# A change to a kernel

A Trainium2 kernel in raw Bass. Each change is traced through the code before it is run; then its result is given, and at the end why.

## The inputs

From the reference program:

~~~python
D_MODEL = 1024
BATCH = 1
SEQ = 128
DEPTH = 2
DEC_BATCH = 1
DEC_SEQ = 512
PAST_LEN = 128
GRID_W = 64
N_MIXERS = 2
N_MLA_LAYERS = (DEPTH + 1) // 2
N_NAT_LAYERS = DEPTH // 2
MLA_HEADS = 16
MLA_NOPE_DIM = 64
MLA_ROPE_DIM = 32
MLA_V_DIM = 64
MLA_Q_LORA = 384
MLA_KV_LORA = 256
MLA_IN_DIM = MLA_Q_LORA + MLA_KV_LORA + MLA_ROPE_DIM
MLA_SCALE = (MLA_NOPE_DIM + MLA_ROPE_DIM) ** -0.5
ROPE_THETA = 10000.0
NAT_HEADS = 16
NAT_HEAD_DIM = D_MODEL // NAT_HEADS
NAT_SCALE = NAT_HEAD_DIM ** -0.5
WIN_H = 8
WIN_W = 16
Q_COLS = WIN_W
K_COLS = 2 * WIN_W
N_COL_BLOCKS = GRID_W // Q_COLS
N_EXPERTS = 16
N_GROUPS = 4
EXPERTS_PER_GROUP = N_EXPERTS // N_GROUPS
TOPK_GROUPS = 1
TOP_K = 2
D_EXPERT = 256
Q_BLOCK = 128
NORM_EPS = 1e-6
NEG_INF = -1e30
kernel_name = 'hybrid_mla_natten_grouped_moe_diffusion_step'
~~~

The reference program's inputs, by name, type and shape:

~~~text
x_prompt: float32 [1, 128, 1024]
x_sample: float32 [1, 512, 1024]
cache_mla_ckv: float32 [1, 1, 128, 256]
cache_mla_krope: float32 [1, 1, 128, 32]
cache_nat_k: float32 [1, 1, 128, 16, 64]
cache_nat_v: float32 [1, 1, 128, 16, 64]
c: float32 [1, 1024]
c_ctx: float32 [1024]
w_ada: float32 [2, 1024, 6144]
b_ada: float32 [2, 6144]
norm_mix: float32 [2, 1024]
norm_ffn: float32 [2, 1024]
norm_final: float32 [1024]
mla_w_in: float32 [1, 1024, 672]
mla_q_norm: float32 [1, 384]
mla_w_uq: float32 [1, 384, 1536]
mla_kv_norm: float32 [1, 256]
mla_w_ukv: float32 [1, 256, 2048]
mla_w_o: float32 [1, 1024, 1024]
nat_w_qkv: float32 [1, 1024, 3072]
nat_rpb: float32 [1, 16, 15, 31]
nat_w_o: float32 [1, 1024, 1024]
w_router: float32 [1024, 16]
router_bias: float32 [16]
moe_w_gate: float32 [2, 16, 1024, 256]
moe_w_up: float32 [2, 16, 1024, 256]
moe_w_down: float32 [2, 16, 256, 1024]
~~~

## The kernel

This version passes the check below. Parts that the changes do not touch are left out, as marked.

~~~python
from contextlib import ExitStack
import numpy as np
import concourse.bass as bass
from concourse import mybir
F32 = mybir.dt.float32
I32 = mybir.dt.int32
U32 = mybir.dt.uint32
ALU = mybir.AluOpType
ACT = mybir.ActivationFunctionType
AXX = mybir.AxisListType.X
P = 128
D = 1024
KD = D // P
NT = 5
CTX = 4
TOK = NT * P
DEPTH = 2
# ... lines 18 to 35 left out
MAXT = E + XTILES
TILES = MAXT + 2
STAT = E - 1
# ... lines 39 to 65 left out
        at = C_MASK + n * LOCAL
# ... lines 67 to 89 left out
def build(nc, a, o):
    with ExitStack() as ctx:
# ... lines 92 to 96 left out
        X = sb("resid", NT * D)
        W = sb("weights", 3 * 4096)
        HT = sb("ht", KD * TOK)
        R = sb("rows", 6 * D)
# ... lines 101 to 105 left out
        adab = sb("ada_bias", 2 * P)
        latG = sb("latG", QL + KVL)
        st = sb("stats", 160)
        rt = sb("route", 1340 + 96)
        rti = sb("slot_of", 6 * NT, P, U32)
        rtx = sb("tiles", 32, 1, I32)
        wrt = sb("wrouter", KD * E)
        info = sb("info", 30)
        PS = ctx.enter_context(nc.psum_tensor("PS", [P, 8 * 512], F32))
        mod = modT[:, :].rearrange("p (x c k) -> p x c k", x=2, c=2)
        ident = const[:, C_ID:C_ID + P]
        ones = const[:, C_ONE:C_ONE + 1].to_broadcast([P, P])
        tri = const[:, C_TRI:C_TRI + P]
        def x_(t):
            return X[:, t * D:(t + 1) * D]
# ... lines 121 to 127 stand in the diff
            assert off + n <= 20480
            v = BIG[:, off:off + n]
            return v if k is None else v.rearrange("p (k n) -> p k n", k=k)
        def bank(b, n=512, at=0):
            return PS[:, b * 512 + at:b * 512 + at + n]
        hT = HT[:, :].rearrange("p (k t) -> p k t", k=KD)
        OT = hT
        HB = [big(7296 + i * D, D) for i in range(NT)]
        HM = [big(5120 + i * D, D) for i in range(NT)]
        tmpw = [big(13824 + i * 512, 512) for i in range(2)]
        lat = big(7680, NT * IN_DIM, NT)
        q = big(0, 7680, NT)
        kTh = [big(7680 + i * 768, 768) for i in range(4)]
        qTh = [big(10752 + i * 640, 640) for i in range(4)]
        mv = big(13824, 6144, 6)
        krw = big(19968, 192, 6)
        cqT = R[:, 0:1920].rearrange("p (k t) -> p k t", k=3)
        ckvT = R[:, 1920:3456].rearrange("p (k t) -> p k t", k=2)
        Pm = [[R[:, 3456 + (2 * i + j) * 640:3456 + (2 * i + j + 1) * 640] for j in range(2)] for i in range(2)]
        PTm = [R[:, 0:1280], rt[:, 0:1280]]
        ckc = R[:, 5376:5632]
# ... lines 149 to 157 left out
        biasb = [R[:, i * 1152:(i + 1) * 1152].rearrange("p (v k) -> p v k", v=3) for i in range(4)]
        Pn = [[W[:, 4096 + (2 * i + j) * 384:4096 + (2 * i + j + 1) * 384] for j in range(2)] for i in range(3)]
        PTn = [[W[:, 6400 + (2 * i + j) * 384:6400 + (2 * i + j + 1) * 384] for j in range(2)] for i in range(2)]
# ... lines 161 to 164 left out
        actT = big(13312, DE, 2)
        yb = [big(13568 + i * D, D) for i in range(2)]
        grow = big(512, D)
        last_tok = big(1536, 15)
        moved_tok = big(1552, 13)
        last = big(1568, 26).rearrange("p (x n) -> p x n", x=2)
        moved = big(1600, 22).rearrange("p (x n) -> p x n", x=2)
        first_tok = big(1632, 1)
        tok_at, gate_at = info[:, 0:STAT], info[:, STAT:2 * STAT]
# ... lines 174 to 188 left out
        GU = [big(2304, 4096), big(15616, 4096), W[:, 0:4096], W[:, 4096:8192], HT[:, 0:4096]]
        DN = [W[:, 8192:10240], W[:, 10240:12288], R[:, 0:2048], R[:, 2048:4096]]
        gfin = HT[:, 4096:4096 + D]
# ... lines 192 to 199 left out
        NORMS = ("m0", "f0", "m1", "f1", "fin")
        n_sd, n_rs, n_ha, n_hd, n_tr, n_ta, n_td = (sem(f"norm_{n}") for n in (
            "sqrt", "rstd", "scaled", "h_dve", "transposed", "hT_act", "hT_dve"))
        n_st = sem("norm_stored")
        STORED = ("f0", "f1", "fin")
        def stored(norm):
            return 16 * NT * (2, 4, 5)[STORED.index(norm)]
        def upto(norm, tiles):
            return NORMS.index(norm) * NT + tiles
        def hcol(norm, tiles):
            return upto(norm, tiles) + (3 if norm != "m0" else 0)
        def plain(norm, tiles):
            return ("m0", "m1", "fin").index(norm) * NT + tiles
        def hrow(norm, tiles):
            return STORED.index(norm) * NT + tiles
# ... lines 215 to 217 left out
        m_mm, m_b, m_cp, m_st, m_tr, m_md = (sem(f"ada_{n}") for n in ("products", "bias_in", "rows", "stored", "transposed", "columns"))
# ... lines 219 to 243 left out
        rr_lt, rr_lc, rr_lg, rr_sg, rr_m, rr_cnt, rr_tot, rr_tab, rr_hot, rr_info = (sem(n) for n in (
            "logitsT_parts", "logitsT_copied", "logits", "scores", "choice", "ranks", "choices_summed", "tile_table", "first_slots", "first_info"))
        u_in = [sem(f"expert_gateup_in{i}") for i in range(5)]
        d_in = [sem(f"expert_down_in{i}") for i in range(4)]
        DNS = (4, 4, 3, 3)
        e_gw, e_dw, e_gi, e_ys = ([[sem(f"moe{l}_{n}{i}") for i in range(2)] for l in range(DEPTH)] for n in (
            "gateup_in", "down_in", "rows_in", "y_stored"))
        e_tab, e_next = ([sem(f"moe{l}_{n}") for l in range(DEPTH)] for n in ("tables_ready", "last_tiles_moved"))
        c_in = [sem(f"x_back{t}") for t in range(NT)]
        (e_tr, e_ta, e_td, e_gu, e_sg, e_ga, e_ac, e_at, e_ae, e_dn, e_gr, e_yd) = (
            [sem(f"moe{l}_{n}") for l in range(DEPTH)] for n in (
                "rowsT", "rowsT_act", "rowsT_dve", "gateup", "sigmoid", "silu", "acts", "actsT", "actsT_sbuf",
                "down", "gate_rows", "y_rows"))
        s_out = sem("outputs")
        e_gate = sem("gather_may_start")
# ... lines 259 to 268 stand in the diff
            return i if i < 4 else i - 8
        def row_rank(i):
            return i - 4 if i < 12 else i - 8
        def ada_bank(i):
            return 2 if 12 <= i < 16 else 3 if 4 <= i < 12 else 6 + i % 2
        def ada_out_at(i):
            return ada_bank(i) * 512 + (128 if 4 <= i < 12 else 0)
        def mod_at(i):
            return 2 * 512 + P if i >= 12 else 4 * 512 + i % 2 * P
        def source(what, l, j):
            return a["ada"][l, j] if what == "ada" else a["ukv"] if what == "ukv" else a[what][j]
        def w_rank(g, n):
            every = SLOTS_[0] + SLOTS_[1]
            at = n + g * len(SLOTS_[0])
            return every[:at].count(every[at])
        def w_slot(what, l=0, j=0):
            g = 0 if (what, l, j) in LOADS[0] else 1
            n = LOADS[g].index((what, l, j))
            return SLOTS_[g][n], w_rank(g, n)
        def w_wait(eng, what, l=0, j=0):
            slot, r = w_slot(what, l, j)
            eng.wait_ge(w_in[slot], 16 * (r + 1))
            return slot
        block = ctx.enter_context(nc.Block())
        @block.sync
        def _(sp):
            sp.dma_start(vecs[0:16, :], a["cond"]).then_inc(s_vec, 16)
            sp.dma_start(const[:, :], a["const"][:, 0:NCONST]).then_inc(s_const, 16)
            def static_load(g, n):
                if w_rank(g, n):
                    sp.wait_ge(w_used[SLOTS_[g][n]], w_rank(g, n))
                src = source(*LOADS[g][n])
                slot = SLOTS_[g][n]
                if slot == 3:
                    half = src.shape[1] // 2
                    sp.dma_start(R[:, 0:half], src[:, 0:half]).then_inc(w_in[slot], 16)
                    sp.dma_start(R[:, half:2 * half], src[:, half:]).then_inc(w_half, 16)
                else:
                    sp.dma_start(w_place(slot, src.shape[1]), src).then_inc(w_in[slot], 16)
            for n in range(len(LOADS[0])):
                if n == 1:
                    sp.wait_ge(b_in[2], 16)
                static_load(0, n)
                if LOADS[0][n] == ("ada", 1, 0):
# ... lines 313 to 324 left out
            for l in range(DEPTH):
# ... lines 326 to 328 left out
                def load_dn(n):
                    b = n % 4
                    sp.dma_start(DN[b], a["down"][l][n]).then_inc(d_in[b], 16)
                def static_done(slot):
                    return sum(x.count(slot) for x in SLOTS_[:l + 1])
# ... lines 334 to 345 left out
                load_dn(0)
                if l == 0:
                    load_dn(1)
                sp.wait_ge(e_gi[l][1], 16)
                if l == 1:
                    load_dn(1)
                sp.wait_ge(w_used[0], static_done(0))
                load_gu(2)
                sp.wait_ge(e_gi[l][0], 16)
                sp.wait_ge(n_hd, 2 * hrow(f"f{l}", NT))
                load_dn(2)
                if l == 0:
                    sp.wait_ge(w_used[1], static_done(1))
                    load_gu(3)
                load_dn(3)
                sp.wait_ge(rr_lg, NT * (l + 1))
                load_gu(4)
# ... lines 363 to 371 stand in the diff
                    free = sp.value_load(rtx[0:1, bass.ds(i + MAXT, 1)], min_val=11, max_val=21)
                    for j in range(2):
                        dn = sp.value_load(rtx[0:1, bass.ds(i * 2 + (STAT - 1 + j), 1)], min_val=0, max_val=E - 1)
                        gu = sp.value_load(rtx[0:1, bass.ds(i * 2 + (STAT + j), 1)], min_val=0, max_val=E - 1)
                        sp.wait_ge(e_dn[l], free + j)
# ... lines 377 to 392 stand in the diff
                            sp.wait_ge(c_in[NT - 1], 16)
                            for h in range(4):
                                bias_in_head(h)
            sp.wait_ge(s_out, 16 * 3)
            sp.wait_ge(ko_out, 16)
        @block.gpsimd
        def _(pool):
            chain = [0]
            def link(ins):
                chain[0] += 1
                ins.then_inc(s_pool, 1)
                pool.wait_ge(s_pool, chain[0])
            def spread(dst, l, cond, m, sm):
                pool.dma_start(dst, bass.AP(modD.tensor, ((l * 2 + cond) * 48 + m) * P, [[0, P], [1, D]])).then_inc(sm, 16)
            def rows_in(s, l, m):
# ... lines 408 to 432 left out
            for v, (d0, d1) in enumerate(((0, 31), (7, 23))):
                for r in range(ROWS):
                    ins = pool.tensor_scalar(toep[:, v, r, TOEP - 16 - d1:TOEP - 16 - d0, :], rpbr[:, 31 - d1:31 - d0, 7 - r:15 - r], -1.0, None, ALU.mult)
# ... lines 436 to 451 left out
            def rotate(src, dst, t, nh):
# ... lines 453 to 456 left out
                link(pool.tensor_tensor(tm[0], x1, cs, ALU.mult))
                link(pool.tensor_tensor(tm[1], x2, sn, ALU.mult))
                link(pool.tensor_tensor(tm[2], x1, sn, ALU.mult))
                link(pool.tensor_tensor(tm[3], x2, cs, ALU.mult))
# ... lines 461 to 470 left out
            pool.nop().then_inc(l_qr, 1)
# ... lines 472 to 476 left out
            pool.nop().then_inc(l_qr, 1)
# ... lines 478 to 508 left out
            for l in range(DEPTH):
# ... lines 510 to 519 left out
                def rows_of(token, par):
                    pool.indirect_dma_start(gat[par], None, hD[l], bass.IndirectOffsetOnAxis(
                        ap=token.bitcast(U32), axis=0)).then_inc(e_gi[l][par], 16)
                pool.wait_ge(n_st, stored(s))
                pool.wait_ge(n_tr, upto(s, NT))
                pool.wait_ge(rr_info, 2 * l + 1)
                rows_of(first_tok, 1)
                pool.wait_ge(rr_info, 2 * l + 2)
                rows_of(tok_at[:, 2:3], 0)
                def add_rows(token, par):
                    pool.indirect_dma_start(xD[l], bass.IndirectOffsetOnAxis(ap=token.bitcast(U32), axis=0),
                                            yb[par], None, compute_op=ALU.add).then_inc(e_ys[l][par], 16)
                def last_token(n):
                    return last_tok[:, n:n + 1]
                def add_static(n):
                    pool.wait_ge(e_yd[l], n + 1)
                    if n:
                        pool.wait_ge(e_ys[l][(n - 1) % 2], 16 * ((n - 1) // 2 + 1))
                    add_rows(tok_at[:, n:n + 1], n % 2)
                for n in range(3, STAT + 2):
                    if n == STAT:
                        pool.wait_ge(e_tab[l], 1)
                    pool.wait_ge(e_tr[l], n - 1)
                    rows_of(tok_at[:, n:n + 1] if n < STAT else last_token(n - STAT + 3), n % 2)
                    if n >= 4:
                        add_static(n - 4)
                add_static(STAT - 2)
                if l == 1:
                    pool.wait_ge(rr_lg, NT * 2)
                    pool.dma_start(gfin, bass.AP(a["gfin"].tensor, 0, [[0, P], [1, D]])).then_inc(r_ab, 16)
                pool.wait_ge(rr_tab, l + 1)
                trips = pool.value_load(rtx[0:1, 31:32], min_val=1, max_val=5)
                with pool.Fori(0, trips) as i:
                    for par in range(2):
                        pool.wait_ge(e_gi[l][par], i * 16 + 16 * 8)
                        pool.wait_ge(e_ys[l][par], i * 16 + 16 * 7)
                    pool.nop().then_inc(e_gate, 1)
                    pool.tensor_copy(moved_tok, last_tok[:, 2:15]).then_inc(e_next[l], 1)
                    pool.wait_ge(e_next[l], i * 2 + 1)
                    pool.nop().then_inc(e_gate, 1)
                    pool.tensor_copy(last_tok[:, 0:13], moved_tok).then_inc(e_next[l], 1)
# ... lines 561 to 573 stand in the diff
                add_rows(last_token(2), 0)
        @block.tensor
        def _(pe):
            def release(what, l=0, j=0):
                if w_used[w_slot(what, l, j)[0]] is not None:
                    pe.nop().then_inc(w_used[w_slot(what, l, j)[0]], 1)
            def transpose(dst, src, n=P):
                return pe.transpose(dst, src, const[0:n, C_ID:C_ID + n])
            def ada(l, j):
                i = l * 12 + (FRONT.index(j) if l * 12 + j < 4 else j)
                if i >= 2:
                    pe.wait_ge(m_cp, i if 4 <= i <= 16 else i - 1)
                if 13 <= i < 16:
                    pe.wait_ge(m_md, col_rank(i))
                slot = w_wait(pe, "ada", l, j)
                w = w_(slot, KD, 512)
                for k in range(KD):
                    if slot == 3 and k == KD // 2:
                        pe.wait_ge(w_half, 16)
                    for g in range(4):
                        ins = pe.matmul(PS[32 * g:32 * g + 2, ada_out_at(i):ada_out_at(i) + P], condT[:, 2 * k:2 * k + 2],
                                        w[:, k, g * P:(g + 1) * P], start=(k == 0), stop=(k == KD - 1))
                ins.then_inc(m_mm, 1)
                pe.wait_ge(m_mm, i + 1)
                release("ada", l, j)
# ... lines 599 to 660 left out
            def first_rows(l, tiles, halves=(0, 1)):
                for t in tiles:
# ... lines 663 to 705 left out
            ada(0, FRONT[0])
# ... lines 707 to 712 left out
            ada(0, FRONT[1])
            x_transposes("m0", 4)
            mod_transpose(1)
            for p in (2, 3):
                ada(0, FRONT[p])
                mod_transpose(p)
            w = [w_(w_wait(pe, "win", 0, j), KD, 336) for j in range(1)]
            for u, (t, j) in enumerate(WIN):
# ... lines 721 to 725 left out
                if u in (4, 5, 7, 9):
                    lat_transposes((4, 5, 7, 9).index(u))
# ... lines 728 to 836 left out
            for w in range(NW + 2):
                if w < NW:
# ... lines 839 to 847 left out
                    if i == (1 if p else 0):
                        if w:
                            pe.wait_ge(a_ex, 2 * w)
                        ada(0, 4 + p)
# ... lines 852 to 871 left out
            def out_projection(l):
# ... lines 873 to 876 left out
                for t in range(NT):
# ... lines 878 to 903 left out
                    if l == 0 and t < 4:
                        ada(1, t)
# ... lines 906 to 916 left out
                first_rows(l, (NT - 1,)).then_inc(e_tr[l], 1)
                first_tokens(l)
                totals(l)
            def moe(l):
                trips = None
                def rows_T(par, gi):
                    pe.wait_ge(e_gi[l][par], gi)
                    for c in range(KD):
                        ins = transpose(bank(3, P, c * P), gat[par][:, c * P:(c + 1) * P])
                    ins.then_inc(e_tr[l], 1)
                def gateup(b, w_in_, w_ready, rows_ready):
                    pe.wait_ge(w_in_, w_ready)
                    pe.wait_ge(e_ta[l], rows_ready)
                    pe.wait_ge(e_td[l], rows_ready)
                    w = GU[b].rearrange("p (k n) -> p k n", k=KD)
                    for k in range(KD):
                        ins = pe.matmul(bank(0), gatT[:, k, :], w[:, k, :], start=(k == 0), stop=(k == KD - 1))
                    ins.then_inc(e_gu[l], 1)
                def acts_T(ready):
                    pe.wait_ge(e_ac[l], ready)
# ... lines 937 to 943 stand in the diff
                        pe.wait_ge(e_yd[l], free)
# ... lines 945 to 951 stand in the diff
                    if n == 0:
                        tile_tables(l)
                    if n < STAT - 1:
                        rows_T((n + 1) % 2, 16 * (n // 2 + 1))
                    if n:
                        b = (n - 1) % 4
                        down(b, d_in[b], 16 * (DNS[b] * l + (n - 1) // 4 + 1), n, n - 1 or None)
                    acts_T(n + 1)
                pe.wait_ge(rr_tab, l + 1)
                trips = pe.value_load(rtx[0:1, 31:32], min_val=1, max_val=5)
                with pe.Fori(0, trips) as i:
                    rows_T(1, i * 16 + 16 * 8)
                    for j in range(2):
                        gateup(j, e_gw[l][j], i * 16 + 16, i * 2 + (STAT + 1 + j))
                        if j == 0:
# ... lines 967 to 973 stand in the diff
            out_projection(0)
            moe(0)
            def v_unit(u):
# ... lines 977 to 983 stand in the diff
            for u, (t, j) in enumerate(WIN):
                if u == 2:
                    wv.append(w_(w_wait(pe, "qkv", 0, 5), KD, 512))
                pe.wait_ge(n_ta, hcol("m1", t + 1))
                pe.wait_ge(n_td, hcol("m1", t + 1))
# ... lines 989 to 996 stand in the diff
            pe.wait_ge(kc_in, 32)
            for c in range(KD):
                ins = transpose(bank(0, P, c * P), kcr[:, c * P:(c + 1) * P])
            ins.then_inc(kc_tr, 1)
            for n, u in enumerate(QK):
                if n % 4 == 0:
                    w = w_(w_wait(pe, "qkv", 0, u // 4), KD, 512)
                if n == 1:
                    pe.wait_ge(kc_ta, 1)
                    pe.wait_ge(kc_td, 1)
                if n >= 2:
                    pe.wait_ge(qk_ea if n % 2 == 0 else qk_ed, n // 2)
                b = (2, 0)[n % 2]
                m = u % 4
# ... lines 1011 to 1014 left out
                if n % 4 == 3:
                    pe.wait_ge(qk_mm, n + 1)
                    release("qkv", 0, u // 4)
                if n in ADA_QK:
                    ada(1, 8 + ADA_QK.index(n))
# ... lines 1020 to 1089 left out
        def _(act):
# ... lines 1091 to 1095 left out
            def rms(s, t):
                i = NORMS.index(s)
# ... lines 1098 to 1102 left out
            def f_stage(l):
                s = f"f{l}"
                def store(t):
                    act.wait_ge(n_hd, 2 * hrow(s, t + 1))
                    act.dma_start(hD[l][t * P:(t + 1) * P, :], HB[t]).then_inc(n_st, 16)
# ... lines 1108 to 1119 left out
                for t in range(NT):
# ... lines 1121 to 1130 left out
                    act.dma_start(xD[l][t * P:(t + 1) * P, :], x_(t)).then_inc(n_st, 16)
# ... lines 1132 to 1141 left out
            def norm_fin():
                for t in range(NT + 2):
# ... lines 1144 to 1146 left out
                    if t >= 2:
                        v = t - 2
                        act.wait_ge(n_ha, plain("fin", v + 1))
                        act.dma_start(o["y"][v * P:(v + 1) * P, :], HB[v]).then_inc(n_st, 16)
                act.wait_ge(n_st, stored("fin"))
# ... lines 1152 to 1174 left out
            junk = R[:, 5632:5632 + QL]
# ... lines 1176 to 1273 left out
            def moe(l):
                def rows_T(ready, b=3):
                    act.wait_ge(e_tr[l], ready)
                    act.activation(gatT[:, 0:4, :], bank(b).rearrange("p (c n) -> p c n", c=4), ACT.Copy).then_inc(e_ta[l], 1)
                def sigmoid(ready, free):
                    act.wait_ge(e_gu[l], ready)
                    if free is not None:
                        act.wait_ge(e_ga[l], free)
                    act.activation(sig, bank(0, DE), ACT.Sigmoid).then_inc(e_sg[l], 1)
                act.wait_ge(n_st, stored(f"f{l}"))
                rows_T(1, 4)
                for n in range(STAT):
                    sigmoid(n + 1, n or None)
                    if n < STAT - 1:
                        rows_T(n + 2)
                act.wait_ge(rr_tab, l + 1)
                trips = act.value_load(rtx[0:1, 31:32], min_val=1, max_val=5)
                with act.Fori(0, trips) as i:
                    rows_T(i * 2 + (STAT + 1))
                    for j in range(2):
                        sigmoid(i * 2 + (STAT + 1 + j), i * 2 + (STAT + j))
                        if j == 0:
                            rows_T(i * 2 + (STAT + 2))
# ... lines 1297 to 1302 stand in the diff
            moe(0)
            def v_out(u):
                act.wait_ge(g_mm, AT_MM["vproj"] + u + 1)
                t, j = WIN[u]
                act.activation(nv[:, t, j * 512:(j + 1) * 512], bank(4), ACT.Copy).then_inc(g_ea, 1)
            for t in range(NT + 1):
                if t < NT:
                    act.wait_ge(c_in[t], 16)
                    rms("m1", t)
                if t >= 1:
                    v = t - 1
                    act.wait_ge(n_tr, upto("m1", v + 1))
                    for k in range(4):
                        ins = act.activation(hT[:, k, v * P:(v + 1) * P], bank(2 * (v % 2), P, k * P), ACT.Identity,
                                             scale=mod[:, 1, v // CTX, k:k + 1], bias=mod[:, 0, v // CTX, k:k + 1])
                    ins.then_inc(n_ta, 1)
                if t == 3:
                    v_out(0)
            for u in (2, 4, 6, 8):
                v_out(u)
# ... lines 1323 to 1352 left out
        def _(dve):
# ... lines 1354 to 1358 left out
            def tt(dst, x, y, op):
                return dve.tensor_tensor(dst, x, y, op)
            def rstd(s, t):
                i = NORMS.index(s)
# ... lines 1363 to 1365 left out
            def norm_fin():
                i = NORMS.index("fin")
                rs = st[:, 50 + 5 * i:55 + 5 * i]
                for t in range(NT):
# ... lines 1370 to 1373 left out
                    dve.scalar_tensor_tensor(out=HB[t], in0=x_(t), scalar=rs[:, t:t + 1], in1=gfin, op0=ALU.mult, op1=ALU.mult).then_inc(n_ha, 1)
            def mod_copy(i):
                dve.wait_ge(m_mm, i + 1)
# ... lines 1377 to 1381 left out
            def mod_columns(i):
# ... lines 1383 to 1389 left out
                ins = tt(dst, src, vecT[:, at + 4 * j:at + 4 * j + 4].unsqueeze(1).to_broadcast([P, 2, 4]), ALU.add)
                if j >= 2:
                    link(ins)
                    gain = vecT[:, at + 16 + k0:at + 20 + k0].unsqueeze(1).to_broadcast([P, 2, 4])
                    ins = dve.scalar_tensor_tensor(out=dst, in0=dst, scalar=1.0, in1=gain, op0=ALU.add, op1=ALU.mult)
                ins.then_inc(m_md, 1)
            def ada_rows(i):
                dve.wait_ge(m_mm, i + 1)
# ... lines 1398 to 1402 left out
                ins = tt(modrow[:, :], PS[:, ada_out_at(i):ada_out_at(i) + P], adab[:, 0:P], ALU.add)
                if i % 12 in (8, 9):
                    link(ins)
                    ins = dve.scalar_tensor_tensor(out=modrow[:, :], in0=modrow[:, :], scalar=1.0, in1=adab[:, P:2 * P], op0=ALU.add, op1=ALU.mult)
# ... lines 1407 to 1413 left out
            tt(condT[:, :].rearrange("p (k c) -> p c k", c=2), vecT[:, 0:16].rearrange("p (c k) -> p c k", c=2),
               st[:, 144:160].rearrange("p (c k) -> p c k", c=2), ALU.mult).then_inc(s_cond, 1)
            def x_scaled(t):
                rstd("m0", t)
                dve.wait_ge(n_rs, t + 1)
                dve.tensor_scalar(HB[t], x_(t), st[:, 50 + t:51 + t], None, ALU.mult).then_inc(n_ha, 1)
# ... lines 1420 to 1422 left out
            def modulated(ks):
                for c0, c1 in ((0, 256), (256, 512), (512, 640)):
                    for k in ks:
                        c = c0 // 512
                        h = hT[:, k, c0:c1]
                        ins = dve.tensor_scalar(h, h, mod[:, 1, c, k:k + 1], mod[:, 0, c, k:k + 1], ALU.mult, ALU.add)
# ... lines 1429 to 1463 left out
            def lat_norm(t):
# ... lines 1465 to 1471 left out
                for (c0, c1), i in (((0, QL), at), ((QL, QL + KVL), at + 1)):
                    dve.scalar_tensor_tensor(out=lat[:, t, c0:c1], in0=lat[:, t, c0:c1], scalar=st[:, i:i + 1],
                                             in1=latG[:, c0:c1], op0=ALU.mult, op1=ALU.mult).then_inc(l_n, 1)
# ... lines 1475 to 1477 left out
            def q_store(u):
                dve.wait_ge(g_mm, AT_MM["uq"] + u + 1)
                n, t = divmod(u, NT)
                dve.tensor_scalar(q[:, t, n * 384:(n + 1) * 384], bank(5, 384), MLA_SCALE, None, ALU.mult).then_inc(g_ed, 1)
# ... lines 1482 to 1527 left out
            def o_out(l, w):
# ... lines 1529 to 1532 left out
                tt(ot, ot, PS[:, RB:RB + P], ALU.mult).then_inc(a_o, 1)
# ... lines 1534 to 1557 left out
            def tables_out(l):
                dve.wait_ge(rr_cnt, 8 * l + 8)
                spare = const[:, C_SPARE:C_SPARE + 1]
                toks, gates = bank(6, TILES), bank(6, TILES, TILES)
                dve.tensor_scalar(tok_at.bitcast(U32), toks[:, 0:STAT], spare, 2048.0, ALU.min, ALU.add).then_inc(rr_info, 1)
                link(dve.tensor_copy(gate_at, gates[:, 0:STAT]))
                for at in (last_tok[:, 2:15], last[:, 0]):
                    dve.tensor_scalar(at.bitcast(U32), toks[:, STAT - 1:], spare, 2048.0, ALU.min, ALU.add)
                dve.tensor_copy(last[:, 1], gates[:, STAT - 1:]).then_inc(e_tab[l], 1)
            def f_stage(l):
                s = f"f{l}"
                i = NORMS.index(s)
# ... lines 1570 to 1581 left out
                ext, base = (rt[:, 1000 + 16 * n:1016 + 16 * n] for n in range(2))
# ... lines 1583 to 1589 left out
                def x_half(t, j):
                    u = 2 * t + j
                    dve.wait_ge(g_mm, AT_MM[f"wo{l}"] + u + 1)
                    tt(tmpw[j], bank(4 + j), row(4 + t // CTX)[:, j * 512:(j + 1) * 512], ALU.mult).then_inc(g_ed, 1)
                    dve.wait_ge(g_ed, AT_ED[f"wo{l}"] + u + 1)
                    xs = x_(t)[:, j * 512:(j + 1) * 512]
                    ins = tt(xs, xs, tmpw[j], ALU.add)
                    if j == 1:
                        ins.then_inc(x_rdy, 1)
                def h_rows(t):
# ... lines 1600 to 1603 left out
                    for j in range(2):
                        n = slice(j * 512, (j + 1) * 512)
                        link(dve.scalar_tensor_tensor(out=HB[t][:, n], in0=x_(t)[:, n], scalar=rs[:, t:t + 1], in1=row(t // CTX)[:, n],
                                                      op0=ALU.mult, op1=ALU.mult))
                        tt(HB[t][:, n], HB[t][:, n], row(2 + t // CTX)[:, n], ALU.add).then_inc(n_hd, 1)
# ... lines 1609 to 1611 left out
                def groups(t):
# ... lines 1613 to 1615 left out
                    link(tt(bi[:, t, :], sc[:, t, :], rt[:, 1320:1336], ALU.add))
                    b = bi[:, t, :].rearrange("p (g q j) -> p g q j", q=2, j=2)
                    h4, l4 = (v.rearrange("p (g q) -> p g q", q=2) for v in (hi, lo))
                    tt(h4, b[:, :, :, 0], b[:, :, :, 1], ALU.max)
                    link(tt(l4, b[:, :, :, 0], b[:, :, :, 1], ALU.min))
                    tt(g_a, h4[:, :, 0], h4[:, :, 1], ALU.max)
                    tt(g_b, h4[:, :, 0], h4[:, :, 1], ALU.min)
                    link(tt(g_c, l4[:, :, 0], l4[:, :, 1], ALU.max))
                    link(tt(g_b, g_b, g_c, ALU.max))
                    link(tt(g_a, g_a, g_b, ALU.add))
                def first_max(dst, v, n, minus):
                    link(reduce(mx, v, ALU.max))
                    link(dve.scalar_tensor_tensor(out=key[:, 0:n], in0=v, scalar=mx, in1=first[:, 0:n], op0=ALU.is_equal, op1=ALU.mult))
# ... lines 1629 to 1633 left out
                def choose(t):
                    first_max(gm, g_a, G4, True)
                    m = ms[:, t, :]
                    link(dve.scalar_tensor_tensor(out=m.rearrange("p (g j) -> p g j", j=4), in0=gm.unsqueeze(2).to_broadcast([P, G4, 4]), scalar=-NEG,
                                                  in1=bi[:, t, :].rearrange("p (g j) -> p g j", j=4), op0=ALU.mult, op1=ALU.add))
                    for c in range(2):
                        first_max(oh[c][:, t, :], m, E, False)
                        if c == 0:
                            link(dve.scalar_tensor_tensor(out=m, in0=oh[0][:, t, :], scalar=3 * NEG, in1=m, op0=ALU.mult, op1=ALU.add))
                    ins = tt(M[:, t, :], oh[0][:, t, :], oh[1][:, t, :], ALU.add)
                    if t in (0, NT - 1):
                        ins.then_inc(rr_m, 1)
                    else:
                        link(ins)
                        tt(upto_M[t], upto_M[t - 1], M[:, t, :], ALU.add).then_inc(rr_m, 1)
                def first_places(t):
                    dve.wait_ge(rr_cnt, 8 * l + max(t + 1, 2))
                    link(dve.scalar_tensor_tensor(out=u2[:, t], in0=rank[:, t, 0:2], scalar=1.0, in1=M[:, t, 0:2], op0=ALU.add, op1=ALU.mult))
# ... lines 1652 to 1683 left out
                tt(upto_M[NT - 1], upto_M[NT - 2], M[:, NT - 1, :], ALU.add).then_inc(rr_tot, 1)
                link(tt(tm, oh[0], sc, ALU.mult))
                link(reduce(sm[4], tm, ALU.add))
                link(tt(tm, oh[1], sc, ALU.mult))
                link(reduce(sm[5], tm, ALU.add))
                dve.wait_ge(n_st, stored(s))
                dve.wait_ge(e_tr[l], 1)
                dve.tensor_copy(gatT[:, 4:8, :], bank(5).rearrange("p (c n) -> p c n", c=4)).then_inc(e_td[l], 1)
                info_out(l)
                link(tt(sm[6], sm[4], sm[5], ALU.add))
                link(dve.reciprocal(sm[7], sm[6]))
                for c in range(2):
                    tt(sm[10 + c], sm[4 + c], sm[7], ALU.mult)
                dve.wait_ge(rr_cnt, 8 * l + 7)
                w3 = wide[:, 0:E * 4].rearrange("p (e j) -> p e j", j=4)
                link(tt(w3, total.unsqueeze(2).to_broadcast([P, E, 4]), rk[:, K_STEP:K_STEP + 4].unsqueeze(1).to_broadcast([P, E, 4]), ALU.is_gt))
                link(reduce(ext, w3, ALU.add))
                w4 = wide.rearrange("p (e f) -> p e f", f=E)
                link(tt(w4, rk[:, K_LT:K_LT + E * E].rearrange("p (e f) -> p e f", f=E), ext.unsqueeze(1).to_broadcast([P, E, E]), ALU.mult))
                link(reduce(base, w4, ALU.add))
                incl = rt[:, 1032:1048]
                tt(incl, base, ext, ALU.add)
                link(dve.scalar_tensor_tensor(out=base, in0=base, scalar=float(P), in1=rk[:, K_BASE:K_BASE + E], op0=ALU.mult, op1=ALU.add))
                link(dve.scalar_tensor_tensor(out=pos, in0=rank, scalar=float(P), in1=base.unsqueeze(1).to_broadcast([P, NT, E]),
                                              op0=ALU.is_ge, op1=ALU.mult))
                link(tt(pos, pos, rank, ALU.add))
                link(tt(pos, pos, const[:, C_E128:C_E128 + E].unsqueeze(1).to_broadcast([P, NT, E]), ALU.add))
                for c in range(2):
                    link(tt(tm, oh[c], pos, ALU.mult))
# ... lines 1713 to 1718 left out
                link(tt(in_tile, rk[:, K_IOTA:K_IOTA + TILES].unsqueeze(1).to_broadcast([P, n, TILES]),
                        at[:, 0:n].unsqueeze(2).to_broadcast([P, n, TILES]), ALU.is_equal))
                for c in range(2):
                    q = slice(c * NT, (c + 1) * NT)
                    tt(paid[:, q, 0], in_tile[:, q], pay2.unsqueeze(2).to_broadcast([P, NT, TILES]), ALU.mult)
                tt(paid[:, :, 1], in_tile, rt[:, 970:980].unsqueeze(2).to_broadcast([P, n, TILES]), ALU.mult)
                tt(place, rk[:, K_IOTA:K_IOTA + P].unsqueeze(1).to_broadcast([P, n, P]),
# ... lines 1726 to 1730 left out
                link(tt(cm, incl[0:1, :].unsqueeze(1).to_broadcast([1, XTILES, E]),
# ... lines 1732 to 1738 left out
            def moe(l):
                def rows_T(ready):
                    dve.wait_ge(e_tr[l], ready)
                    dve.tensor_copy(gatT[:, 4:8, :], bank(4).rearrange("p (c n) -> p c n", c=4)).then_inc(e_td[l], 1)
                def acts(gate, ready, free):
                    dve.wait_ge(e_sg[l], ready)
                    tt(sig, sig, bank(0, DE), ALU.mult).then_inc(e_ga[l], 1)
                    dve.wait_ge(e_ga[l], ready)
                    if free is not None:
                        dve.wait_ge(e_at[l], free)
                    dve.scalar_tensor_tensor(out=actv, in0=sig, scalar=gate, in1=bank(0, DE, DE),
                                             op0=ALU.mult, op1=ALU.mult).then_inc(e_ac[l], 1)
                def acts_T(ready):
                    dve.wait_ge(e_at[l], ready)
                    dve.tensor_copy(actT, bank(5, DE).rearrange("p (c n) -> p c n", c=2)).then_inc(e_ae[l], 1)
                def gate_rows(token, first, second):
                    tok = token.bitcast(U32)
                    dve.tensor_scalar(rs_[:, 120:121], tok, float(CTX * P), None, ALU.is_lt)
                    dve.tensor_scalar(rs_[:, 121:122], tok, float(CTX * P), None, ALU.is_ge).then_inc(e_gr[l], 1)
                    dve.wait_ge(e_gr[l], first)
# ... lines 1759 to 1771 stand in the diff
                    if n == 2:
                        dve.wait_ge(e_tab[l], 1)
                    acts(gate_at[:, n:n + 1], n + 1, n or None)
                    if n < STAT - 1:
                        rows_T(n + 2)
# ... lines 1777 to 1800 stand in the diff
                dve.wait_ge(g_mm, AT_MM["vproj"] + u + 1)
                t, j = WIN[u]
                dve.tensor_copy(nv[:, t, j * 512:(j + 1) * 512], bank(5)).then_inc(g_ed, 1)
            for t in range(NT + 1):
                if t < NT:
                    rstd("m1", t)
# ... lines 1807 to 1812 stand in the diff
                    for k in range(4, 8):
                        ins = dve.tensor_scalar(hT[:, k, v * P:(v + 1) * P], bank(2 * (v % 2) + 1, P, (k - 4) * P),
# ... lines 1815 to 1822 stand in the diff
            for n in range(16):
                if n % 2:
                    u = QK[n]
                    dve.wait_ge(qk_mm, n + 1)
                    if u < 8:
                        dve.tensor_scalar(qT[:, u, :], bank(0, 640), -NAT_SCALE, None, ALU.mult).then_inc(qk_ed, 1)
                    else:
                        dve.tensor_copy(kT[:, u - 8, :], bank(0, 640)).then_inc(qk_ed, 1)
                if n in ADA_QK:
                    ada_rows(20 + ADA_QK.index(n))
                if n == 8:
                    dve.wait_ge(kc_tr, 2)
                    dve.tensor_copy(kout[:, 512:], bank(5)).then_inc(kc_td, 1)
            for w in range(NW + 3):
                if w < NW:
# ... lines 1838 to 1868 left out
def kernel(**inputs):
# ... lines 1870 to 1879 left out
    down = a["moe_w_down"].reshape(DEPTH, E, 2, P, D).transpose(0, 1, 3, 2, 4)
# ... lines 1881 to 1884 left out
    arrays = {
# ... lines 1886 to 1889 left out
        "ada": np.stack([chunks(w, 512) for w in a["w_ada"]], 0),
# ... lines 1891 to 1894 left out
        "qkv": chunks(a["nat_w_qkv"][0], 512),
        "wo1": chunks(a["nat_w_o"][0], 512),
        "gu": gu.reshape(DEPTH, E, P, KD * 2 * DE),
        "down": down.reshape(DEPTH, E, P, 2 * D),
# ... lines 1899 to 1911 left out
    ins = {n[3:]: nc.dram_tensor(n, v.shape, F32, kind="ExternalInput").ap() for n, v in arrays.items()}
# ... lines 1913 to 1920 left out
~~~

## The check

Each version is built for the chip and then run in the instruction-level simulator with its race detector on. The run must end, and the outputs must be finite and agree with the reference within bounds. A version can fail by a data race, a semaphore race, a deadlock, NaN or inf, wrong values, a read of memory that it has not written, or a refusal by the build. The simulator fills memory that was never written with NaN and refuses most reads of bytes that still belong to an earlier tile.

## Change 1, to the kernel above

~~~diff
--- before.py
+++ after.py
@@ -121,7 +121,7 @@
         def row(i):
             return R[:, i * D:(i + 1) * D]
         def w_place(slot, n):
-            return R[:, 0:n] if slot == 3 else HT[:, 0:n] if slot == 4 else W[:, slot * 4096:slot * 4096 + n]
+            return R[:, 0:n] if slot == 3 else X[:, 0:n] if slot == 4 else W[:, slot * 4096:slot * 4096 + n]
         def w_(slot, k, n):
             return w_place(slot, k * n).rearrange("p (k n) -> p k n", k=k)
         def big(off, n, k=None):
@@ -259,10 +259,10 @@
         FRONT = (0, 2, 1, 3)
         LOADS = [[("ada", 0, j) for j in FRONT] + [("win", 0, 0), ("win", 0, 1), ("uq", 0, 0), ("uq", 0, 1), ("ukv", 0, 0)]
                  + [("ada", 0, j) for j in range(4, 12)] + [("wo0", 0, 0), ("wo0", 0, 1)] + [("ada", 1, j) for j in range(4)],
-                 [("qkv", 0, 4), ("ada", 1, 4), ("ada", 1, 5), ("qkv", 0, 5), ("ada", 1, 6), ("ada", 1, 7)] + [("qkv", 0, 2), ("qkv", 0, 3)]
+                 [("ada", 1, 4), ("qkv", 0, 4), ("qkv", 0, 5), ("ada", 1, 5), ("ada", 1, 6), ("ada", 1, 7)] + [("qkv", 0, 2), ("qkv", 0, 3)]
                  + [("ada", 1, 8), ("ada", 1, 9), ("qkv", 0, 0), ("ada", 1, 10), ("ada", 1, 11), ("qkv", 0, 1), ("wo1", 0, 0), ("wo1", 0, 1)]]
         SLOTS_ = [[0, 1, 2, 3, 0, 1, 2, 0, 2] + [0, 1] * 4 + [0, 1] + [2] * 4,
-                  [1, 0, 4, 2, 0, 0, 1, 2, 0, 0, 1, 0, 0, 2, 0, 2]]
+                  [4, 1, 2, 0, 0, 0, 1, 2, 0, 0, 1, 0, 0, 2, 0, 2]]
         def in_columns(i):
             return i % 12 < 4
         def col_rank(i):
@@ -363,9 +363,11 @@
                 for n in range(5, STAT):
                     sp.wait_ge(e_gu[l], n - 4)
                     load_gu(n)
-                    if n < STAT:
-                        sp.wait_ge(e_dn[l], n - 4)
-                        load_dn(n - 1)
+                    sp.wait_ge(e_dn[l], n - 4)
+                    load_dn(n - 1)
+                    if l == 0 and n == 8:
+                        sp.wait_ge(n_st, stored("f0"))
+                        static_load(1, 0)
                 sp.wait_ge(rr_tab, l + 1)
                 trips = sp.value_load(rtx[0:1, 31:32], min_val=1, max_val=5)
                 with sp.Fori(0, trips) as i:
@@ -377,16 +379,13 @@
                         sp.dma_start(DN[2 + j], a["down"][l][bass.ds(dn, 1)]).then_inc(e_dw[l][j], 16)
                         sp.wait_ge(e_gu[l], free + (j + 1))
                         sp.dma_start(GU[j], a["gu"][l][bass.ds(gu, 1)]).then_inc(e_gw[l][j], 16)
-                if l == 0:
-                    sp.wait_ge(e_gu[l], STAT)
-                    for n in range(3):
-                        static_load(1, n)
                 sp.wait_ge(e_dn[l], trips * 2 + (STAT - 2))
                 last = sp.value_load(rtx[0:1, bass.ds(trips * 2 + (STAT - 1), 1)], min_val=0, max_val=E - 1)
                 sp.dma_start(DN[2], a["down"][l][bass.ds(last, 1)]).then_inc(e_dw[l][0], 16)
                 if l == 0:
+                    static_load(1, 1)
                     sp.wait_ge(c_in[2], 16)
-                    for n in range(3, len(LOADS[1])):
+                    for n in range(2, len(LOADS[1])):
                         static_load(1, n)
                         if n == 8:
                             sp.wait_ge(s_toepd, 16)
@@ -561,13 +560,13 @@
                     pool.wait_ge(e_next[l], i * 2 + 2)
                     pool.nop().then_inc(e_gate, 1)
                     for j in range(2):
-                        pool.wait_ge(e_tr[l], i * 2 + (STAT + 1 + j))
-                        pool.nop().then_inc(e_gate, 1)
-                        rows_of(last_token(3 + j), 1 - j)
                         pool.wait_ge(e_yd[l], i * 2 + (STAT + j))
                         pool.wait_ge(e_ys[l][1 - j], i * 16 + (112, 128)[j])
                         pool.nop().then_inc(e_gate, 1)
                         add_rows(last_token(j), j)
+                        pool.wait_ge(e_tr[l], i * 2 + (STAT + 1 + j))
+                        pool.nop().then_inc(e_gate, 1)
+                        rows_of(last_token(3 + j), 1 - j)
                 pool.wait_ge(e_yd[l], trips * 2 + STAT)
                 pool.wait_ge(e_ys[l][1], trips * 16 + 16 * 7)
                 pool.nop().then_inc(e_gate, 1)
@@ -937,7 +936,7 @@
                     for c in range(2):
                         ins = transpose(bank(5, P, c * P), actv[:, c * P:(c + 1) * P])
                     ins.then_inc(e_at[l], 1)
-                def down(b, w_in_, w_ready, tiles, free):
+                def down(b, w_in_, w_ready, tiles, free, out=1):
                     pe.wait_ge(w_in_, w_ready)
                     pe.wait_ge(e_ae[l], tiles)
                     if free is not None:
@@ -945,7 +944,7 @@
                     w = DN[b].rearrange("p (k n) -> p k n", k=2)
                     for n in range(2):
                         for k in range(2):
-                            ins = pe.matmul(bank(1 + n), actT[:, k, :], w[:, k, n * 512:(n + 1) * 512], start=(k == 0), stop=(k == 1))
+                            ins = pe.matmul(bank(out + n), actT[:, k, :], w[:, k, n * 512:(n + 1) * 512], start=(k == 0), stop=(k == 1))
                     ins.then_inc(e_dn[l], 1)
                 for n in range(STAT):
                     gateup(n % 5, u_in[n % 5], 16 * (3 * l + n // 5 + 1), n + 1)
@@ -967,7 +966,7 @@
                             rows_T(j, i * 16 + 16 * 8)
                         down(2 + j, e_dw[l][j], i * 16 + 16, i * 2 + (STAT + j), i * 2 + (STAT - 1 + j))
                         acts_T(i * 2 + (STAT + 1 + j))
-                down(2, e_dw[l][0], trips * 16 + 16, trips * 2 + STAT, trips * 2 + (STAT - 1))
+                down(2, e_dw[l][0], trips * 16 + 16, trips * 2 + STAT, None, 3)
                 pe.wait_ge(e_dn[l], trips * 2 + STAT)
                 pe.wait_ge(e_ta[l], trips * 2 + STAT)
                 pe.wait_ge(e_td[l], trips * 2 + STAT)
@@ -977,7 +976,6 @@
                 t, j = WIN[u]
                 gemm_unit("vproj", u, 512, KD, lambda k: hT[:, k, t * P:(t + 1) * P], lambda k: wv[j][:, k, :])
             ada(1, 4)
-            ada(1, 5)
             x_transposes("m1", 0)
             x_transposes("m1", 1)
             wv = [w_(w_wait(pe, "qkv", 0, 4), KD, 512)]
@@ -989,8 +987,8 @@
                 v_unit(u)
                 if u < 3:
                     x_transposes("m1", u + 2)
-                if u in (7, 9):
-                    ada(1, 6 + (7, 9).index(u))
+                if u in (5, 7, 9):
+                    ada(1, 5 + (5, 7, 9).index(u))
                 if u >= 8:
                     pe.wait_ge(g_mm, AT_MM["vproj"] + u + 1)
                     release("qkv", 0, u - 4)
@@ -1297,6 +1295,8 @@
                 warm(ACT.Sqrt)
                 act.wait_ge(e_ys[l][0], trips * 16 + 16 * 8)
                 act.wait_ge(e_ys[l][1], trips * 16 + 16 * 7)
+                if l == 0:
+                    act.wait_ge(m_mm, 17)
                 for t in range(NT):
                     act.dma_start(x_(t), xD[l][t * P:(t + 1) * P, :]).then_inc(c_in[t], 16)
             f_stage(0)
@@ -1759,13 +1759,13 @@
                     dve.tensor_scalar(grow, row(4), rs_[:, 120:121], None, ALU.mult).then_inc(e_gr[l], 1)
                     dve.wait_ge(e_gr[l], second)
                     dve.scalar_tensor_tensor(out=grow, in0=row(5), scalar=rs_[:, 121:122], in1=grow, op0=ALU.mult, op1=ALU.add).then_inc(e_gr[l], 1)
-                def y_out(ready, gates, par, free):
+                def y_out(ready, gates, par, free, b=1):
                     dve.wait_ge(e_dn[l], ready)
                     dve.wait_ge(e_gr[l], gates)
                     if free is not None:
                         dve.wait_ge(e_ys[l][par], free)
-                    tt(yb[par][:, 0:512], bank(1), grow[:, 0:512], ALU.mult)
-                    tt(yb[par][:, 512:], bank(2), grow[:, 512:], ALU.mult).then_inc(e_yd[l], 1)
+                    tt(yb[par][:, 0:512], bank(b), grow[:, 0:512], ALU.mult)
+                    tt(yb[par][:, 512:], bank(b + 1), grow[:, 512:], ALU.mult).then_inc(e_yd[l], 1)
                 dve.wait_ge(r_g, 32 * (2 * l + 2))
                 tables_out(l)
                 for n in range(STAT):
@@ -1777,24 +1777,30 @@
                     if n:
                         y_out(n, 3 * n, (n - 1) % 2, (n - 1) // 2 * 16 or None)
                     acts_T(n + 1)
-                    gate_rows(tok_at[:, n:n + 1], 3 * n + 1, 3 * n + 2)
+                    if n < STAT - 1:
+                        gate_rows(tok_at[:, n:n + 1], 3 * n + 1, 3 * n + 2)
+                base = 3 * (STAT - 1)
                 trips = dve.value_load(rtx[0:1, 31:32], min_val=1, max_val=5)
                 with dve.Fori(0, trips) as i:
                     rows_T(i * 2 + (STAT + 1))
+                    dve.wait_ge(e_gr[l], i * 8 + base)
+                    gate_rows(last[:, 0, 0:1], i * 8 + (base + 1), i * 8 + (base + 2))
                     for j in range(2):
                         at = 1 + j
-                        dve.wait_ge(e_gr[l], i * 8 + 3 * STAT)
                         acts(last[:, 1, at:at + 1], i * 2 + (STAT + 1 + j), i * 2 + (STAT + j))
                         if j == 0:
                             rows_T(i * 2 + (STAT + 2))
                         acts_T(i * 2 + (STAT + 1 + j))
-                        y_out(i * 2 + (STAT + j), i * 8 + 3 * (STAT + j), j, i * 16 + 16 * 7)
-                        gate_rows(last[:, 0, at:at + 1], i * 8 + (3 * (STAT + j) + 1), i * 8 + (3 * (STAT + j) + 2))
-                    dve.wait_ge(e_gr[l], i * 8 + (3 * STAT + 6))
+                        y_out(i * 2 + (STAT + j), i * 8 + (base + 3 + 3 * j), j, i * 16 + 16 * 7)
+                        if j == 0:
+                            gate_rows(last[:, 0, at:at + 1], i * 8 + (base + 4), i * 8 + (base + 5))
+                    dve.wait_ge(e_gr[l], i * 8 + (base + 6))
                     dve.tensor_copy(moved, last[:, :, 2:13]).then_inc(e_gr[l], 1)
-                    dve.wait_ge(e_gr[l], i * 8 + (3 * STAT + 7))
+                    dve.wait_ge(e_gr[l], i * 8 + (base + 7))
                     dve.tensor_copy(last[:, :, 0:11], moved).then_inc(e_gr[l], 1)
-                y_out(trips * 2 + STAT, trips * 8 + 3 * STAT, 0, trips * 16 + 16 * 7)
+                dve.wait_ge(e_gr[l], trips * 8 + base)
+                gate_rows(last[:, 0, 0:1], trips * 8 + (base + 1), trips * 8 + (base + 2))
+                y_out(trips * 2 + STAT, trips * 8 + (base + 3), 0, trips * 16 + 16 * 7, 3)
             f_stage(0)
             moe(0)
             def v_out(u):
@@ -1807,6 +1813,8 @@
                     dve.wait_ge(n_rs, upto("m1", t + 1))
                     at = 50 + 5 * NORMS.index("m1") + t
                     dve.tensor_scalar(HM[t], x_(t), st[:, at:at + 1], None, ALU.mult).then_inc(n_ha, 1)
+                if t == NT:
+                    v_out(1)
                 if t >= 1:
                     v = t - 1
                     dve.wait_ge(n_tr, upto("m1", v + 1))
@@ -1815,8 +1823,8 @@
                                                 mod[:, 1, v // CTX, k:k + 1], mod[:, 0, v // CTX, k:k + 1], ALU.mult, ALU.add)
                     ins.then_inc(n_td, 1)
             for n, u in enumerate((1, 3, 5, 7, 9)):
-                v_out(u)
                 if n >= 1:
+                    v_out(u)
                     ada_rows(15 + n)
             dve.wait_ge(kc_tr, 1)
             dve.tensor_copy(kcT[:, 4:8, :], bank(1).rearrange("p (c n) -> p c n", c=4)).then_inc(kc_td, 1)
~~~

### Trace

1. Hunks in order.
- `w_place`: slot 4 moves from HT[0:4096] to X[0:4096], which is x_(0) to x_(3).
- `LOADS`/`SLOTS_` group 1: now ada14 in slot 4, qkv4 in 1, qkv5 in 2, and ada15, ada16, ada17 in 0; the rest is unchanged.
- SP: `static_load(1, 0)` at n == 8; the e_gu wait with three loads is dropped; load (1,1) comes after the last DN[2]; the rest start at 2.
- Pool loop: add before gather.
- PE: `down` gets `out`; the last down goes to banks 3 and 4 with free None.
- PE: ada(1,5) moves to u == 5.
- ACT: waits m_mm 17 before reloading x.
- DVE: `y_out` gets `b`; tile 14's gate_rows moves to the top of the first trip, and the one behind j=1's y_out to the top of the next trip or behind the loop; v_out(1) is hoisted to t == NT.

2. Constants. E=16 and STAT=15. The `last` view has 13 entries and is filled from `toks[:, STAT - 1:]`, so TILES=27. Entry 0 of `last[:,0]` is tile 14.

3. Is X dead when SP writes it? SP waits `n_st` at `stored("f0")` = 16\*5\*2 = 160, the sum of the five hD and five xD stores. No single DMA is inferred from a partial count, so the Trainium skill's warning about shared DMA semaphores (DMA: Bandwidth & Descriptors) does not bite. The store of hD waits n_hd, which follows the DVE reads of x_(t). SP has also waited n_hd for all tiles. X is free. The slot has w_rank 0, so no w_used wait is needed, and w_in[4] is raised once to 16, which is what w_wait asks.

4. Who next writes X? ACT's `act.dma_start(x_(t), xD...)`. It would race with PE reading the ada14 weights, but `act.wait_ge(m_mm, 17)` stands before it. ada(1,4) is i=16, and its last matmul brings m_mm to 17. Can that wait cycle? PE reaches ada(1,4) after moe(0). It needs m_cp 16, w_in[4] from SP at n=8, and e_ta/e_td at trips\*2+15, which ACT raised inside its loop. None depends on the reload, so there is no cycle.

5. Load (1,1), qkv4, into W[4096:8192] = GU[3]. The static users are tiles 3, 8 and 13. SP has waited e_dn >= trips\*2+13, at least 15, which is the down of tile 14, issued after gateup 13. The skill says matmuls complete in program order, so GU[3] is free. The removed e_gu 15 wait protected W slots and HT; HT is no longer a target. Load 2 (slot 2 = DN[0], DN[1], last used by tiles 12 and 13) and load 3 (slot 0 = GU[2], last tile 12) come later still, past c_in[2].

6. Slot chain. Slot 0 has the same number of entries as before (ada15 replaces ada14), so static_done is unchanged. Load 4 (ada16) waits for the release of ada15 at u=5, load 5 for ada16 at u=7, load 6 for qkv4 at u=8, load 7 for qkv5 at u=9, load 8 for ada17 at u=9. PE needs qkv5 at u=2, and it is loaded before any of these waits. The chain advances.

7. ada against DVE. ada(1,5), i=17, waits m_cp 16, writes bank 7. ada(1,6) waits m_cp 17 at u=7; `ada_rows(16)` follows v_out(3). ada(1,7) waits m_cp 18; ada_rows(17) follows v_out(5) and m_mm 18, raised just after v_unit(5). No circle. The bias loads for these rows lie in left-out lines.

8. v_out(1) at t == NT waits for vproj unit 1. PE issues x_transposes 0, 1, v_unit 0, transposes 2, v_unit 1, transposes 3, v_unit 2, transposes 4. Unit 1 needs hT of an early tile, and DVE has finished v=0..3 by then. Its write, nv, is placed in a left-out line. ACT already writes part of nv at t == 3, while HM[3] can still be live. The order of g_ed increments does not change.

9. Last down, banks 3 and 4. The last users are rows_T: ACT reads bank 3, DVE bank 4. Could they still be reading? PE's `gateup(1, ...)` of the last trip waits e_ta and e_td at (trips-1)\*2+17 = trips\*2+15, which covers the last rows_T. So free None is safe. y_out of tile 13+2\*trips reads banks 1 and 2 meanwhile, different banks. e_dn: 14 static, 2 per trip, one more = trips\*2+15, the value `y_out(..., 3)` waits for. The rewrite of bank 3 by x_transposes m1 and of bank 4 by v_unit depends on x returned after e_ys, hence after that y_out. ada(1,4) writes bank 6 only.

10. e_gr counts. Each gate_rows adds 3; n=0..13 gives 42 = base. The static y_out at n=14 waits 42. Trip 0: wait 42, gate_rows of last[0] with 43, 44, ending at 45; y_out j=0 waits 45; gate_rows of last[1] with 46, 47, ending at 48; y_out j=1 waits 48; moves bring 49 and 50. A trip adds 8. Trip 1 waits 50, closing the read of the shifted `last`. After the loop: wait 42+8\*trips, gates +1, +2, y_out +3. All agree.

11. Tokens. Trip i, j=0 is tile 14+2i = last[0] after i shifts; j=1 is last[1]; the tail is last[0] after all shifts, tile 14+2\*trips. grow is overwritten only after the preceding y_out on the same DVE. Is strict FIFO enough? It need not be: the write of grow waits e_gr at `first`, raised by a DVE instruction issued after that y_out, and reads of grow keep their e_gr waits. `last[:, 0]` is written as U32 before e_tab, awaited at n == 2. Rows 4 and 5 are read later than before, but e_yd and e_ys still follow that read.

12. Pool reorder. Could the add block gathers that the add needs? Tile 14's y_out needs e_gi[0] and e_gi[1] at 128, and the static part gathers eight per parity. In trip i e_yd 15+2i and 16+2i need only tiles already gathered (i\*16+128). The e_ys waits 112 and 128 are met by the adds of tile 13 and then 14. DVE's j=1 y_out needs e_ys[1] 112+16i, from the previous add. Gathers still wait e_tr 16+2i and 17+2i before overwriting gat, and the next trip's top waits cover offset reads before last_tok moves. PE only waits longer for the next rows.

13. Forecast. No fault survived. The riskiest new access is the weight load into X with the x reload behind it, closed by `sp.wait_ge(n_st, stored("f0"))` and `act.wait_ge(m_mm, 17)`. Residual doubt sits in the left-out placement of nv and the ada bias loads. The version should pass.

Verdict before the run: it passes the check (chance of passing: 87 in 100).

### Result

The version passed the check. It also gave the right result on a Trainium2 chip.

## Why change 1 passed

A near version failed with a data race:

~~~text
RaceCondition: Single-core race (core 0)
WRITE(resid) without proper synchronization with prior op READ(resid) which is PE instruction #2398, but this WRITE is only synchronized with PE instructions through #2397. The current op is SDMA packets on HWDGE queue of Activation (qActDynamicHW) engines 0,1,2,3,4,5,6,7,8,9,10,11,12,13,14,15 (#15 on engine 0).
Prior Instruction I-4833 :  PE Matmult wait:S[w_in4]>=16 out=[dt.float32@PS_set+3072:[[4096, 2], [1, 128]]] in=[dt.float32@resid_set:[[5120, 128], [1, 128]], dt.float32@condT_set:[[16, 128], [1, 2]]] start_tensor_calc=True stop_tensor_calc=False tile_size=(128, 32) tile_position=(0, 0) 
[cut]
~~~

From that version to this one:

~~~diff
--- before.py
+++ after.py
@@ -1296,4 +1296,6 @@
                 act.wait_ge(e_ys[l][0], trips * 16 + 16 * 8)
                 act.wait_ge(e_ys[l][1], trips * 16 + 16 * 7)
+                if l == 0:
+                    act.wait_ge(m_mm, 17)
                 for t in range(NT):
                     act.dma_start(x_(t), xD[l][t * P:(t + 1) * P, :]).then_inc(c_in[t], 16)
~~~

Slot 4 now lies in `X[:, 0:n]`, so the weights for `ada(1, 4)` occupy x_(0) to x_(3). ACT later refills those bytes with `act.dma_start(x_(t), xD[l]...)`.

The nearby `e_ys` waits show that the expert row additions are done. They do not depend on PE having read the slot, since `ada(1, 4)` comes after moe(0) on PE.

`act.wait_ge(m_mm, 17)` supplies the order. `ada(1, 4)` has i = 16, and `ins.then_inc(m_mm, 1)` sits on its last matmul. Matmuls complete in program order (TensorE page), so 17 covers every read of the slot.

The near version lacks exactly this wait. Its message names a write of `resid` from the Activation queue against PE #2398, with synchronization only through #2397. That matmul waits on `w_in4`, reads the first 128 columns of `resid` and writes `PS_set+3072`, which is 6 * 512, the bank of i = 16. So the pair comes from the message, and the deciding rule, that a write must be ordered after the earlier read, comes from it too.

No cycle arises, because `ada(1, 4)` needs nothing from the reload. On the other side, SP waits `n_st` at 160, all ten stores of the f0 stage, before it puts weights into X.

The trace in hindsight. Step 4 decided it: it named the reload against the weight reads, closed it with the m_mm wait and checked for a cycle. Step 3 closed the opposite order. One detail of step 4 is false: it says that ACT raised both e_ta and e_td, but the printed `rows_T` of DVE raises e_td and ACT's raises only e_ta. The conclusion stands, because neither loop waits for the reload. The recounted values hold: m_mm 17, n_st 160, e_gr 42, 45, 48 and 50, e_dn trips*2+15, e_ys 112 and 128. Step 8 guessed that unit 1 needs an early tile, since `WIN` is not printed, and it left the placement of nv open; step 7 left the bias loads open. The pass settles these doubts for the simulator run, and the chip run separately gave the right result.

To carry over. When a weight slot is moved into a buffer that a later DMA refills, look for a wait before that refill that covers the last matmul that reads the slot; waits on the source of the refilled data do not cover a matmul issued after the work they wait for.
